# A change to a kernel

A Trainium2 kernel in raw Bass. Each change is traced through the code before it is run; then its result is given, and at the end why.

## The inputs

From the reference program:

~~~python
D_MODEL = 1024
BATCH = 1
SEQ = 256
DEPTH = 2
DEC_BATCH = 8
DEC_SEQ = 1
PAST_LEN = 2048
PAGE_SIZE = 128
GLA_HEADS = 4
GLA_DK = D_MODEL // 2 // GLA_HEADS
GLA_DV = D_MODEL // GLA_HEADS
GLA_RANK = 16
GLA_NORMALIZER = 16.0
GLA_CHUNK = 64
ATT_HEADS = 16
ATT_KV_HEADS = 4
ATT_DH = D_MODEL // ATT_HEADS
IDX_HEADS = 8
IDX_DH = 64
TOPK_MAX = 256
ATT_QBLK = 32
N_BUCKETS = 32
MAX_DISTANCE = 128
N_EXPERTS = 64
TOP_K = 8
N_GROUPS = 8
TOPK_GROUPS = 4
EXPERT_FF = 256
SHARED_FF = 256
ROUTE_SCALE = 2.5
MOE_BLK = 128
EPS = 1e-6
N_GLA_LAYERS = (DEPTH + 1) // 2
N_DSA_LAYERS = DEPTH // 2
kernel_name = 'gla_dsa_moe_hybrid_step'
~~~

The reference program's inputs, by name, type and shape:

~~~text
x_prompt: float32 [1, 256, 1024]
x_sample: float32 [8, 1, 1024]
c_prompt: float32 [1, 1024]
c_sample: float32 [8, 1024]
state_gla: float32 [1, 8, 4, 128, 256]
cache_k: float32 [1, 160, 128, 4, 64]
cache_v: float32 [1, 160, 128, 4, 64]
cache_idx_k: float32 [1, 160, 128, 64]
page_table: int32 [8, 16]
rel_bias: float32 [32, 16]
w_ada: float32 [2, 1024, 6144]
b_ada: float32 [2, 6144]
norm_mix: float32 [2, 1024]
norm_ffn: float32 [2, 1024]
norm_final: float32 [1024]
gla_w_in: float32 [1, 1024, 3088]
gla_w_g2: float32 [1, 16, 512]
gla_b_g2: float32 [1, 512]
gla_gnorm: float32 [1, 256]
gla_w_out: float32 [1, 1024, 1024]
dsa_w_in: float32 [1, 1024, 2120]
dsa_idx_ln_g: float32 [1, 64]
dsa_idx_ln_b: float32 [1, 64]
dsa_w_out: float32 [1, 1024, 1024]
moe_w_router: float32 [2, 1024, 64]
moe_router_bias: float32 [2, 64]
moe_w_gate: float32 [2, 64, 1024, 256]
moe_w_up: float32 [2, 64, 1024, 256]
moe_w_down: float32 [2, 64, 256, 1024]
shared_w_gate: float32 [2, 1024, 256]
shared_w_up: float32 [2, 1024, 256]
shared_w_down: float32 [2, 256, 1024]
~~~

## The kernel

This version passes the check below. Parts that the changes do not touch are left out, as marked.

~~~python
from contextlib import ExitStack
import math
import numpy as np
import concourse.bass as bass
from concourse import mybir
from concourse.bass import IndirectOffsetOnAxis, ds
F32 = mybir.dt.float32
BF16 = mybir.dt.bfloat16
I32 = mybir.dt.int32
U32 = mybir.dt.uint32
ALU = mybir.AluOpType
ACT = mybir.ActivationFunctionType
# ... lines 13 to 15 left out
KT = D // P
SEQ, DEC = 256, 8
TOK = SEQ + DEC
TP = 3 * P
TT = 3
GH, GDK, GDV, CH = 4, 128, 256, 64
NE, TOPK, NG, TOPG, FF = 64, 8, 8, 4, 256
# ... lines 23 to 38 left out
for _name, _w in (("ident", 128), ("tri", 128), ("gmask", 128), ("slot", 64), ("fold", 9), ("gtri", 64),
                  ("valid", 3), ("pcol", 1), ("jcol", 1), ("iota", NOV), ("scanm", 256),
                  ("m16", 128), ("rev", 128), ("expand", 128), ("cau", 128), ("row", 1), ("kvsel", 4), ("ones", 1), ("ones1024", 128),
# ... lines 42 to 55 left out
def constants():
    c = {k: np.zeros((P, w), np.float32) for k, (_, w) in CONST.items()}
    p, f = np.arange(P)[:, None], np.arange(P)[None, :]
    c["ident"][:] = p == f
# ... lines 60 to 79 left out
    c["ones1024"][:] = 1 / 1024
# ... lines 81 to 118 left out
def build(nc, ins, outs):
    ctx = ExitStack()
    with ctx:
# ... lines 122 to 124 left out
        def S(name):
            if name not in sems:
                sems[name] = ctx.enter_context(nc.semaphore(name))
            return sems[name]
# ... lines 129 to 143 left out
        PS = ctx.enter_context(nc.psum_tensor("PS", [P, 8, 512], F32))
        cst = sb("cst", [P, NCONST])
        K = {k: cst[:, o:o + w] for k, (o, w) in CONST.items()}
        ring = sb("ring", [P, WS, 3, THIRD])
        xT = sb("xT", [P, KT, TOK])
        hT = sb("hT", [P, KT, TP])
# ... lines 150 to 185 left out
        def bank(i, n=512):
# ... lines 187 to 219 left out
        def item_ready(eng, item):
            s, n = item
            eng.wait_ge(S(f"slot_loaded{s}"), 48 * n)
# ... lines 223 to 242 left out
        it_ada = [plan(3), None]
        it_gla = []
        for n_ada in (2, 2, 1, 0):
            it_gla += plan(1)
            it_ada[0] += plan(n_ada)
        it_gout = plan(2)
        it_sh = [plan(1)[0], None]
        after = [(it_sh[0][0] + i) % WS for i in range(1, WS)]
        it_ada[1] = plan(4, at=after)
# ... lines 252 to 258 left out
        it_ada[1] += plan(4, at=[sa, sd, sb_, sc_])
# ... lines 260 to 298 left out
        def pe_setup():
            pe.wait_ge(S("setup_in"), N_SETUP)
            pe.wait_ge(S("c_silu"), 1)
            for k in range(KT):
                m = pe.transpose(PS[:, 0, 16 * k:16 * k + 9], crow2[0:9, k * P:(k + 1) * P], K["ident"][0:9, 0:9])
            m = pe.transpose(PS[:, 1, 0:48], vrow[0:48, :], K["ident"][0:48, 0:48])
            pe.wait_ge(S("page_rep"), 1)
            pe.transpose(PS[:, 1, 160:168], ptx[0:DEC, :], K["ident"][0:DEC, 0:DEC])
            m = pe.transpose(PS[:, 1, 64:160], brow[0:96, :], K["ident"][0:96, 0:96])
            m.then_inc(S("front_pe"), 1)
            pe.wait_ge(S("x_in"), 48)
            for t in range(TT):
                n = P if t < 2 else DEC
                for half in range(2):
                    for k in range(4):
                        m = pe.transpose(PS[:, 2 + 2 * t + half, k * P:k * P + n],
                                         xrow[0:n, t, (4 * half + k) * P:(4 * half + k + 1) * P], K["ident"][0:n, 0:n])
# ... lines 316 to 320 left out
        def dve_setup():
            dv(dve.memset(cT[:], 0.0))
            dv(dve.memset(hT[:], 0.0))
# ... lines 324 to 349 left out
        def sp_ada(l, items=range(8)):
            for i in items:
                if l and i >= 4:
                    load_wide(it_ada[l][i], ins["w_ada"][l], 768 * i)
                else:
                    load_item(it_ada[l][i], [ada_src(l, 3 * i + t) for t in range(3)])
        def sp_ada_head():
            s, _ = it_ada[0][2]
            for t in range(2):
                sp.dma_start(ring[:, s, t, :], ada_src(0, 6 + t)[:, 0, :]).then_inc(S(f"slot_loaded{s}"), 16)
        def sp_ada_head_last():
            s, _ = it_ada[0][2]
            sp.wait_ge(S(f"slot_loaded{s}"), 32)
            sp.dma_start(ring[:, s, 2, :], ada_src(0, 8)[:, 0, :]).then_inc(S(f"slot_loaded{s}"), 16)
        def pe_ada_sum(l, i, banks, thirds=range(3), used=True):
            item = it_ada[l][i]
            s, _ = item
            for t in thirds:
                u, _, width, ks = ada_third(l, 3 * i + t)
                w = ring[:, s, t, :].rearrange("p (k n) -> p k n", n=width)
                q = width // 4
                for kk, k in enumerate(ks):
                    for g in range(4):
                        m = pe.matmul(PS[32 * g:32 * g + 32, banks[u], 0:q], cT[:, k, :], w[:, kk, q * g:q * g + q],
                                      start=(k == 0), stop=(k == KT - 1), skip_group_check=True)
                if ks[-1] == KT - 1 and t < 2:
                    m.then_inc(S("front_pe"), 1)
            if used:
                m.then_inc(S(f"slot_used{s}"), 1)
        def pe_ada_turn(u, b):
            pe.wait_ge(S("mod_rows"), u + 1)
            if u:
                pe.wait_ge(S("mod_T"), u)
            n, c0 = (2, 512) if u == 4 else (4, 0)
            for j in range(n):
                m = pe.transpose(PS[:, b, P * j:P * j + P], mrow[:, c0 + P * j:c0 + P * j + P], K["ident"])
            m.then_inc(S("mod_fold"), 1)
        ADA_SUMS = {0: 8, 1: 9, 3: 10}
        def act_ada_sum(u, b):
# ... lines 389 to 391 left out
            else:
                item = it_ada[l][(t0 + n) // 3 - 1]
# ... lines 394 to 400 left out
        def dve_ada_unit(u, b):
            l, _, _, c0, width = ADA_UNITS[u]
            n, f0 = width // 512, c0 // P
            dve.wait_ge(S("mod_fold"), u + 1)
            dve.tensor_tensor(modT2[:, l, f0:f0 + 4 * n, :].rearrange("p (g j) c -> p j g c", j=n),
                              PS[:, b, 0:P * n].rearrange("p (j g c) -> p j g c", j=n, g=4)[:, :, :, 0:9],
                              bc(bT[:, 48 * l + f0:48 * l + f0 + 4 * n].rearrange("p (g j) -> p j g", j=n), 3, 9), ALU.add).then_inc(S("mod_T"), 1)
        def late_rows(i):
            if i < 6:
                return kvt[:, 0:3]
            if i < 7:
                return hT[:, 4:7, 0:2 * P]
            return ring[:, it_ada[1][7][0], 0, 0:768].rearrange("p (a n) -> p a n", a=3)
        def pe_late_rows(i, b, b2=None):
            s, _ = it_ada[1][i]
            item_ready(pe, it_ada[1][i])
            for t in range(3):
                for kk in range(2):
                    for g in range(4):
                        m = pe.matmul(PS[32 * g:32 * g + 32, (b2 or b + 1) if t == 2 else b, 256 * (t % 2):256 * (t % 2) + 256],
                                      cT[:, 2 * g + kk, :], wide(s)[:, 2 * g + kk, 256 * t:256 * t + 256],
                                      start=(kk == 0), stop=(kk == 1), skip_group_check=True)
# ... lines 423 to 431 left out
        def pe_late_fold(i, b, c0):
            s, _ = it_ada[1][i]
            pe.wait_ge(S("mod_rows"), i + 2)
            for j in range(6):
                m = pe.matmul(PS[:, b, c0 + 16 * j:c0 + 16 * j + 9], late_rows(i)[:, j // 2, P * (j % 2):P * (j % 2) + P], K["fold"],
                              start=True, stop=True)
            m.then_inc(S("mod_fold"), 1)
            if i == 7:
                pe.wait_ge(S("mod_fold"), 9)
                pe.sem_inc(S(f"slot_used{s}"), 1)
        def dve_late(i, b, c0):
            dve.wait_ge(S("mod_fold"), i + 2)
            dve.tensor_tensor(modT2[:, 1, 6 * i:6 * i + 6, :], PS[:, b, c0:c0 + 96].rearrange("p (k c) -> p k c", c=16)[:, :, 0:9],
                              bc(bT[:, 48 + 6 * i:54 + 6 * i], 2, 9), ALU.add).then_inc(S("mod_T"), 1)
        norm_sq = arena[:, 0:KT * TOK].rearrange("p (k t) -> p k t", k=KT)
        XSQ = [0, 1, 9, 25, 33]
        COLS = [slice(0, P), slice(P, TOK)]
        def act_norm(n, sqbuf, b, between=None):
            if n % 2:
                for k in range(KT):
                    act.wait_ge(S("mix_added"), 8 * ((n - 1) // 2) + k + 1)
                    act.activation(sqbuf[:, k, :], xT[:, k, :], ACT.Square).then_inc(S("x_sq"), 1)
            elif n:
                for h in range(2):
                    for k in range(KT):
                        act.wait_ge(S("ffn_added"), 16 * (n // 2 - 1) + 8 * h + k + 1)
                        act.activation(sqbuf[:, k, COLS[h]], xT[:, k, COLS[h]], ACT.Square).then_inc(S("x_sq"), 1)
                for h in range(2):
                    act.wait_ge(S("x_ms"), n + (n // 2 - 1) + h + 1)
                    act.activation(rstd[:, COLS[h]], PS[:, b + h, COLS[h]], ACT.Sqrt, bias=K["eps"]).then_inc(S("x_rms"), 1)
                return
            else:
                act.wait_ge(S("x_new"), n + 1)
                act.activation(sqbuf[:], xT[:], ACT.Square).then_inc(S("x_sq"), 1)
            if between is not None:
                between()
            act.wait_ge(S("x_ms"), n + n // 2 + 1)
            act.activation(rstd[:], PS[:, b, 0:TOK], ACT.Sqrt, bias=K["eps"]).then_inc(S("x_rms"), 1)
        def pe_norm(n, sqbuf, b):
            if n:
                for h in range(2):
                    for k in range(KT):
                        pe.wait_ge(S("x_sq"), XSQ[n] + 8 * h + max(k, 3 * (1 - h)) + 1)
                        m = pe.matmul(PS[:, b + h, COLS[h]], K["ones1024"], sqbuf[:, k, COLS[h]], start=(k == 0), stop=(k == KT - 1))
                    m.then_inc(S("x_ms"), 1)
                return
            for k in range(KT):
                pe.wait_ge(S("x_sq"), XSQ[n] + (k + 1 if n else 1))
                m = pe.matmul(PS[:, b, 0:TOK], K["ones1024"], sqbuf[:, k, :], start=(k == 0), stop=(k == KT - 1))
            m.then_inc(S("x_ms"), 1)
        def pe_warm(n):
            for _ in range(n):
# ... lines 484 to 490 stand in the diff
            if n % 2 == 0 and n:
                for h in range(2):
                    dve.wait_ge(S("x_rms"), n + (n // 2 - 1) + h + 1)
                    ins_ = dve.reciprocal(rstd[:, COLS[h]], rstd[:, COLS[h]])
                dv(ins_)
                return
            dve.wait_ge(S("x_rms"), n + n // 2 + 1)
            dv(dve.reciprocal(rstd[:], rstd[:]))
        def dve_rms_all(n):
            dve_rms(n)
            dv(dve.tensor_tensor(hT[:, :, 0:TOK], xT[:], bc(rstd[:], 1, KT), ALU.mult))
        def dve_mod_scale(l, part):
            modT = modT2[:, l]
            scale = modT[:, 24 * part + 8:24 * part + 16, :]
            v0 = (VROW["ffn"] if part else VROW["mix"]) + 8 * l
            dv(dve.tensor_scalar(modA[:], scale, 1.0, None, ALU.add))
            dv(dve.tensor_tensor(modA[:], modA[:], bc(vT[:, v0:v0 + 8], 2, 9), ALU.mult))
        def dve_modulate(l, part):
            shift = modT2[:, l, 24 * part:24 * part + 8, :]
            dv(dve.tensor_tensor(hT[:, :, SEQ:TOK], hT[:, :, SEQ:TOK], modA[:, :, 1:9], ALU.mult))
            dve.tensor_tensor(hT[:, :, SEQ:TOK], hT[:, :, SEQ:TOK], shift[:, :, 1:9], ALU.add)
            for k in range(KT):
                dve.tensor_scalar(hT[:, k, 0:SEQ], hT[:, k, 0:SEQ], modA[:, k, 0:1], shift[:, k, 0:1],
                                  ALU.mult, ALU.add).then_inc(S("h_ready"), 1)
        def dve_norm(n, l, part, b):
            shift = modT2[:, l, 24 * part:24 * part + 8, :]
            tail = hT[:, :, SEQ:TOK]
            def scaled(k):
                return dve.scalar_tensor_tensor(out=hT[:, k, 0:SEQ], in0=xT[:, k, 0:SEQ], scalar=modA[:, k, 0:1],
# ... lines 520 to 529 left out
        def act_shift(n, l, part):
            shift = modT2[:, l, 24 * part:24 * part + 8, :]
            for k in range(KT):
                act.wait_ge(S("h_scaled"), KT * (n - 1) + k + 1)
                act.activation(hT[:, k, 0:SEQ], hT[:, k, 0:SEQ], ACT.Identity, bias=shift[:, k, 0:1]).then_inc(S("h_ready"), 1)
# ... lines 535 to 557 left out
        on = [ring[:, it_gout[0][0], 2, D * T:D * T + D] for T in range(2)] + [hT.rearrange("p k t -> p (k t)")[:, 2 * D:2 * D + GDV]]
# ... lines 559 to 581 left out
        def pe_gla():
            pe.wait_ge(S("small_in"), 32)
            for k in range(KT):
                pe_chunk(0, k)
                m = pe.matmul(PS[0:16, 0, 0:TOK], wg1[:, k, :], hT[:, k, 0:TOK], start=(k == 0), stop=(k == KT - 1))
# ... lines 587 to 591 left out
            pe.wait_ge(S("mod_T"), 1)
            for m_ in range(24):
                item = it_gla[m_ // 6]
                if m_ % 6 == 0:
                    item_ready(pe, item)
# ... lines 597 to 604 left out
                for k in range(KT):
                    m = pe.matmul(PS[:, b, 0:TOK], w8_[:, k, (m_ % 6) * P:(m_ % 6 + 1) * P], hT[:, k, 0:TOK],
# ... lines 607 to 611 left out
                if m_ == 1:
                    pe.wait_ge(S("softplus"), 1)
                    item_ready(pe, it_ada[0][2])
                    pe_ada_sum(0, 2, GLA_SUM, (2,))
                if m_ in (3, 5, 9, 11, 13):
                    i = {3: 3, 5: 4, 9: 5, 11: 6, 13: 7}[m_]
                    if i == 6:
                        pe_ada_turn(1, 6)
                    item_ready(pe, it_ada[0][i])
                    pe_ada_sum(0, i, GLA_SUM)
                if m_ == 15:
                    pe_ada_turn(2, 6)
                    pe.wait_ge(S("mod_T"), 3)
# ... lines 625 to 629 left out
        def pe_gla_core(step):
            if step == 0:
                for T in range(2):
                    for j in range(8):
                        m = pe.transpose(PS[:, 2 + 2 * T + j // 4, (j % 4) * P:(j % 4 + 1) * P], pT[:, 8 + j, T * P:(T + 1) * P], K["ident"])
                    m.then_inc(S("gla_pe"), 1)
                for h in range(GH):
                    q = slice(64 * (h % 2), 64 * (h % 2) + DEC)
                    pe.matmul(PS[q, 6, (h // 2) * P:(h // 2 + 1) * P], pT[:, 4 + h, SEQ:TOK], K["ident"], start=True, stop=True)
                    for v in range(2):
                        m = pe.matmul(PS[q, 7, (h // 2) * GDV + v * P:(h // 2) * GDV + (v + 1) * P], pT[:, 8 + 2 * h + v, SEQ:TOK], K["ident"], start=True, stop=True)
                m.then_inc(S("gla_pe"), 1)
            elif step == 1:
                pe.wait_ge(S("gla_dve"), GD["v_tok"] + 2)
                for T in range(2):
                    for h in range(GH):
                        m = pe.transpose(PS[:, 4 + T, h * P:(h + 1) * P], kd[:, h, T * P:(T + 1) * P], K["ident"])
# ... lines 647 to 679 left out
        def pe_within(T):
            b0 = 2 if T else 6
            for h in range(GH):
                m = pe.matmul(PS[:, b0 + h // 2, (h % 2) * GDV:(h % 2 + 1) * GDV], attS[:, T, h, :], vtok[:, T, h * GDV:(h + 1) * GDV],
                              start=(h % 2 == 0), stop=False, skip_group_check=True)
        def pe_across(c):
# ... lines 686 to 688 left out
            for h in range(GH):
                m = pe.matmul(PS[q, b0 + h // 2, (h % 2) * GDV:(h % 2 + 1) * GDV], qb[:, h, c * CH:(c + 1) * CH], Sst[(c - 1) % 2][:, h, :],
                              start=False, stop=True, skip_group_check=True)
            m.then_inc(S("across"), 1)
        def pe_gla_rest():
            pe_outer(3)
            pe.wait_ge(S("proj_act"), 8)
            for h in range(GH):
                pe.matmul(PS[32 * h:32 * h + 32, 0, 0:GDV], K["expand"][64:P, 0:32], cst[64:P, 0:GDV], start=True, stop=False, skip_group_check=True)
# ... lines 698 to 710 left out
            pe_warm(3)
            pe.wait_ge(S("on_ready"), 3)
            for v in range(2):
                m = pe.transpose(PS[:, 1, v * P:(v + 1) * P], on[2][:, v * P:(v + 1) * P], K["ident"])
# ... lines 715 to 723 left out
        def pe_sample_o(b):
            pe.wait_ge(S("sstate"), b + 1)
            for h in range(GH):
                m = pe.matmul(PS[32 * h:32 * h + DEC, 0, 0:GDV], qm[:, h, b, :], sbuf[b % NS][:, h, :], start=False, stop=(b == DEC - 1),
                              skip_group_check=True)
            m.then_inc(S("so"), 1)
        def pe_turn_on(T, half, b, ready):
# ... lines 731 to 733 left out
            for j in range(4):
                m = pe.transpose(PS[:, b, j * P:(j + 1) * P], on[T][:, (4 * half + j) * P:(4 * half + j + 1) * P], K["ident"])
            m.then_inc(S("on_turned"), 1)
        def pe_out_proj(items, src, n):
            for k in range(KT):
                item = items[k // 4]
                if k % 4 == 0:
                    item_ready(pe, item)
# ... lines 742 to 744 left out
                for kk in range(KT):
                    m = pe.matmul(PS[:, 4 + k % 4, 0:TOK], w3[:, kk, (k % 2) * P:(k % 2 + 1) * P], src[:, kk, :],
                                  start=(kk == 0), stop=(kk == KT - 1))
# ... lines 748 to 755 left out
        def dve_out_proj(n):
            if n == 0:
                dve.memset(hT[:, :, TOK:TP], 0.0)
            dve.wait_ge(S("mod_T"), 8 if n else 3)
# ... lines 760 to 765 left out
        def dve_gla():
# ... lines 767 to 769 left out
            for m_ in range(16):
# ... lines 771 to 787 left out
                if m_ == 12:
# ... lines 789 to 795 left out
                    dve_ada_unit(1, 6)
            dve_ada_unit(2, 6)
# ... lines 798 to 879 left out
        def act_gla():
# ... lines 881 to 883 left out
            for h in range(GH):
                ins_ = act.activation(Lg[:, h, :], PS[:, 4 + h, 0:TOK], ACT.Exp, bias=nb[:, h:h + 1], scale=-1.0)
            ac(ins_)
            act.activation(Lg, Lg, ACT.Ln, bias=K["ones"][:, 0:1], scale=1.0).then_inc(S("softplus"), 1)
            act.wait_ge(S("softplus"), 1)
            act.activation(eg, Lg[:, :, SEQ:TOK], ACT.Exp, scale=-1 / 16)
            act.wait_ge(S("gla_dve"), GD["dL"] + 1)
            act.activation(qe, dL, ACT.Exp, scale=-1 / 16).then_inc(S("exps"), 1)
            act.activation(ke, dL, ACT.Exp, scale=1 / 16).then_inc(S("exps"), 1)
            act.wait_ge(S("gla_dve"), GD["dE"] + 1)
            act.activation(dL, dL, ACT.Exp, scale=1 / 16).then_inc(S("exps"), 1)
            act.activation(cL, cL, ACT.Exp, scale=-1 / 16).then_inc(S("exps"), 1)
# ... lines 896 to 902 left out
            for T in range(TT):
# ... lines 904 to 906 left out
                if T < 2:
# ... lines 908 to 911 left out
                    act.activation(oms[:, 0:GH], oms[:, 0:GH], ACT.Sqrt, bias=K["eps"], scale=1 / GDV).then_inc(S("o_rms"), 1)
                else:
                    act.wait_ge(S("so"), DEC)
                    ac(act.activation(on[2], PS[:, 0, 0:GDV], ACT.Square, accum_out=oms[:, 0:1]))
                    act.activation(oms[:, 0:1], oms[:, 0:1], ACT.Sqrt, bias=K["eps"], scale=1 / GDV).then_inc(S("o_rms"), 1)
# ... lines 917 to 985 left out
        eT = arena[:, 0:TP]
        accS = xgT[0].rearrange("p k c -> p (k c)")[0:104, 0:256]
        wr = mrow[:, 0:KT * NE].rearrange("p (k e) -> p k e", k=KT)
        rb = mrow[:, 512:512 + NE]
        hrow_d = [nc.dram_tensor(f"h_rows{l}", (TOK, D), F32, kind="Internal").ap() for l in range(2)]
        PER = dict(route_w=32, logits=1, hrow_T=3, hrow_sb=3, route_exp=1, sh_gu=1, mask=1, place=1,
                   sh_h=1, nch=1, base=1, places=1, QR_T=1, OV=1,
                   over_T=1, sh_silu=1, hrow_out=48, acc=1, lists=7, sel=7, sel_used=7, sh_acc=1)
# ... lines 994 to 1009 left out
        def sp_router(l):
# ... lines 1011 to 1014 left out
            sp.dma_start(wr, ins["moe_w_router"][l].rearrange("(k p) e -> p k e", p=P)).then_inc(S("route_w"), 16)
# ... lines 1016 to 1024 left out
        def sp_experts(l):
# ... lines 1026 to 1030 left out
            sp.wait_ge(S("lists"), PER["lists"] * l + 7)
# ... lines 1032 to 1037 left out
                    load_expert(it_ex[l][u][0], e, l, M(l, f"over_loaded{u}"))
            sp.wait_ge(M(l, "y"), n2 * 2 + NE)
        def route_pe(eng, l, name):
            eng.wait_ge(S("route_pe"), PER["route_pe"] * l + RP[name] + 1)
        def route_dve(eng, l, name):
            eng.wait_ge(S("route_dve"), PER["route_dve"] * l + RD[name] + 1)
        NEXT_SUM = {3: 0, 4: 2}
        def pe_route(l):
# ... lines 1046 to 1056 stand in the diff
                for half in range(2):
                    for k in range(4):
                        m = pe.transpose(PS[0:n, 1 + 2 * T + half, k * P:(k + 1) * P], hT[:, 4 * half + k, T * P:T * P + n], K["ident"])
# ... lines 1060 to 1066 stand in the diff
            m.then_inc(S("route_pe"), 1)
            turn_h(1)
            turn_h(2)
            s = it_sh[l][0]
            wd2 = ring[:, s, 2, :].rearrange("p (k n) -> p k n", k=2)
            def shared_in(t, j, ks=range(KT)):
                for k in ks:
# ... lines 1074 to 1091 stand in the diff
                    m = pe.matmul(PS[:, 1, T * NE:(T + 1) * NE], (triB if T2 == T else onesB)[:], Mb[:, T2, :], start=(T2 == 0), stop=(T2 == T))
# ... lines 1093 to 1115 stand in the diff
            m = pe.matmul(PS[0:NE, 5, 480:481], K["tri"][0:NE, 0:NE], nch[0:NE, :], start=True, stop=True)
            m.then_inc(S("route_pe"), 1)
            route_dve(pe, l, "sh_h")
            for T in range(TT):
                m = pe.transpose(PS[0:NE, 6, T * P:(T + 1) * P], Qall[:, T, 0:NE], K["ident"])
                m = pe.transpose(PS[0:NE, 7, T * P:(T + 1) * P], Rall[:, T, 0:NE], K["ident"])
# ... lines 1122 to 1129 stand in the diff
                    for j in range(2):
                        pe.matmul(PS[:, 2 * T + j, :], hsS[:, kk, T * P:(T + 1) * P], wd2[:, kk, 512 * j:512 * j + 512],
                                  start=(kk == 0), stop=(kk == 1), skip_group_check=True)
                for j in range(4):
                    m = pe.matmul(PS[32 * j:32 * j + DEC, 4, 0:256], hsS[:, kk, SEQ:TOK], wd2[:, kk, 256 * j:256 * j + 256],
                                  start=(kk == 0), stop=(kk == 1), skip_group_check=True)
# ... lines 1136 to 1141 stand in the diff
                m = pe.matmul(PS[:, 6, T * NOV:(T + 1) * NOV], QT[0:NE, T, :], OV[0:NE, :], start=True, stop=False)
                m = pe.matmul(PS[:, 6, T * NOV:(T + 1) * NOV], K["ones1024"][0:NE, :], OVc[0:NE, :], start=False, stop=True)
                m = pe.matmul(PS[:, 6, 128 + T * NOV:128 + (T + 1) * NOV], RT[0:NE, T, :], OV[0:NE, :], start=True, stop=True)
            m = pe.matmul(PS[0:1, 6, 256:256 + NOV], K["pcol"][0:NE, :], OV[0:NE, :], start=True, stop=True)
            m = pe.matmul(PS[0:1, 6, 304:305], K["ones"][0:NE, :], nch[0:NE, :], start=True, stop=True)
            m.then_inc(S("route_pe"), 1)
        LIST_IN = {0: 1, 1: 2, 2: 3, 4: 4, 5: 5, 7: 6}
        LIST_COL = {1: 256, 3: 326, 4: 396}
# ... lines 1150 to 1153 left out
        def pe_between(l, n):
# ... lines 1155 to 1160 left out
            else:
                if n in (2, 4):
                    pe.wait_ge(S("lists"), PER["lists"] * l + LIST_IN[n])
                pe_lists(l, LIST_IN[n])
        def pe_bank6(l, n):
            if n == 4:
                pe.wait_ge(S("over_sb"), l + 1)
            elif n in (2, 6, 8):
                pe.wait_ge(S("lists"), PER["lists"] * l + LIST_IN[n - 1] + 1)
        def pe_lists(l, i):
            pe.wait_ge(S("sel"), PER["sel"] * l + i + 1)
            for m2 in range(7 * i, 7 * i + 7):
                for T in range(TT):
                    m = pe.matmul(list_at(i)[:, 10 * (m2 - 7 * i):10 * (m2 - 7 * i) + 10].rearrange("p (b c) -> p b c", c=5), Sel[:, T, m2 - 7 * i, :],
                                  MV[:, 2 * m2:2 * m2 + 2, T, :], start=(T == 0 and i not in LIST_COL), stop=(T == TT - 1), skip_group_check=True)
            m.then_inc(S("sel_used"), 1)
        def pe_turn_half(l, m, src, nth, half):
# ... lines 1178 to 1182 left out
            for k in range(4):
                ins_ = pe.transpose(PS[:, 6, k * P:(k + 1) * P], xv[:, 4 * half + k, :], K["ident"])
            ins_.then_inc(M(l, "tx"), 1)
        def pe_add(oh, rows, parts):
            for c in parts:
                T, j = c // 2, c % 2
                for y in rows:
                    if c < 4:
                        ins_ = pe.matmul(PS[:, c, :], oh[:, T * P:(T + 1) * P], y[:, 512 * j:512 * j + 512],
                                         start=False, stop=True, skip_group_check=True)
                        continue
                    for j in range(4):
                        ins_ = pe.matmul(PS[32 * j:32 * j + DEC, 4, 0:256], oh[:, SEQ:TOK], y[:, 256 * j:256 * j + 256],
                                         start=False, stop=True, skip_group_check=True)
            return ins_
        def pe_add_pair(l, m, par, parts):
# ... lines 1199 to 1203 left out
            if 4 in parts and isinstance(m, int) and m < 4:
                pe.wait_ge(S("lists"), PER["lists"] * l + (2, 4, 5, 6)[m])
# ... lines 1206 to 1208 left out
        def pe_body(l, i, n, h2, u, s, wsem, wval, over):
# ... lines 1210 to 1220 left out
            for k in range(KT):
                for half in range(2):
                    m = pe.matmul(PS[64 * half:64 * half + 64, 5, 0:256].rearrange("p (g n) -> p g n", g=2), rows[:, k, CAP * b:CAP * b + CAP],
                                  gu[:, :, k, half * P:(half + 1) * P], start=(k == 0), stop=(k == KT - 1), skip_group_check=True)
# ... lines 1225 to 1234 left out
            pe.transpose(PS[:, 5, 256:384], hm[b], K["ident"]).then_inc(M(l, "th"), 1)
# ... lines 1236 to 1241 left out
            pe.wait_ge(M(l, "hT"), n + 1)
            if not isinstance(n, int) or n >= 1:
                pe.wait_ge(M(l, "ysb"), n)
            for kk in range(2):
                for j in range(2):
                    m = pe.matmul(PS[64 * j:64 * j + 64, 7, :], hTt[b][:, kk * CAP:(kk + 1) * CAP],
                                  ring[:, s, 2, kk * D + 512 * j:kk * D + 512 * j + 512], start=(kk == 0), stop=(kk == 1), skip_group_check=True)
# ... lines 1249 to 1256 left out
        def main_and_overflow(eng, l, body, between=None):
# ... lines 1258 to 1265 left out
            eng.wait_ge(S("lists"), PER["lists"] * l + 7)
# ... lines 1267 to 1287 left out
        def pe_combine(l):
            pe.wait_ge(S("acc_row0"), 2 * l + 1)
            for k in range(KT):
                m = pe.transpose(PS[:, k // 4, P * (k % 4):P * (k % 4) + P], ysb[0][:, k * P:(k + 1) * P], K["ident"])
# ... lines 1292 to 1294 left out
            for k in range(KT):
                q = slice(32 * (k // 2), 32 * (k // 2) + DEC)
                m = pe.transpose(PS[:, 4 + k // 2, DEC * (k % 2):DEC * (k % 2) + DEC], accS[q, P * (k % 2):P * (k % 2) + P], K["ident"][q, q])
            m.then_inc(S("acc_T"), 1)
            pe.wait_ge(S("acc_row0"), 2 * l + 2)
            for k in range(KT):
                m = pe.transpose(PS[:, 2 + k // 4, P * (k % 4):P * (k % 4) + P], ysb[1][:, k * P:(k + 1) * P], K["ident"])
# ... lines 1302 to 1310 left out
        def dve_route(l):
            for b in range(2):
                dve.memset(xg[b], 0.0)
            dve.memset(gidx, 0)
            dve.tensor_tensor_scan(iot, K["ones"].broadcast_to([P, TOK]), K["ones"].broadcast_to([P, TOK]), -1.0, ALU.mult, ALU.add)
            dve.tensor_copy(MV[:, :, :, 0], bc(K["pcol"].broadcast_to([P, TT]), 1, NB))
            for T in range(TT):
                dve.memset(MV[:, :, T, 1:2], float(T + 1))
            f = lambda a: a.rearrange("p t e -> p (t e)")
# ... lines 1320 to 1326 stand in the diff
            dve.sem_inc(S("route_dve"), 1)
            for j in range(24):
                ins_ = dve.max(gm[:, j, :], f(sel)[:, 8 * j:8 * j + 8])
            dv(ins_)
            dv(dve.tensor_tensor(gs, gm[:, :, 0], gm[:, :, 1], ALU.add))
            g3 = gs.rearrange("p (t g) -> p t g", g=8)
            v4 = lambda a: a.rearrange("p t (g h) -> p t g h", g=8)
            dv(dve.tensor_tensor(v4(c1), bc(g3, 2, 8), bc(g3, 3, 8), ALU.is_gt))
# ... lines 1335 to 1367 left out
            if l == 0:
                dve_ada_unit(3, 3)
            route_pe(dve, l, "base")
            dv(dve.tensor_copy(base[0:NE, :], PS[0:NE, 5, 480:481]))
            dv(dve.tensor_scalar(OVc[0:NE, :], K["iota"][0:NE, :], base[0:NE, :], None, ALU.is_ge))
            dv(dve.tensor_scalar(OVb[0:NE, :], K["iota"][0:NE, :], base[0:NE, :], None, ALU.subtract))
            route_dve(dve, l, "nch")
            dv(dve.scalar_tensor_tensor(out=OV[0:NE, :], in0=OVb[0:NE, :], scalar=nch[0:NE, :], in1=OVc[0:NE, :], op0=ALU.is_lt, op1=ALU.mult))
            dv(dve.tensor_scalar(OVb[0:NE, :], OVb[0:NE, :], 1.0, -1024.0 * CAP, ALU.add, ALU.mult))
            dv(dve.tensor_tensor(OVc[0:NE, :], OVb[0:NE, :], OV[0:NE, :], ALU.mult))
            route_pe(dve, l, "QR_T")
# ... lines 1379 to 1385 stand in the diff
            dve.tensor_copy(Qall[:, :, NE:NB], PS[:, 6, 0:TT * NOV].rearrange("p (t e) -> p t e", e=NOV))
            dve.tensor_copy(Rall[:, :, NE:NB], PS[:, 6, 128:128 + TT * NOV].rearrange("p (t e) -> p t e", e=NOV))
            dve.tensor_copy(eid[0:1, :], PS[0:1, 6, 256:256 + NOV])
            dv(dve.tensor_scalar(nprf[0:1, :], PS[0:1, 6, 304:305], 0.5, 0.25, ALU.mult, ALU.add))
            dve.tensor_scalar(npr[0:1, :], nprf[0:1, :], 1.0, None, ALU.max).then_inc(S("over_sb"), 1)
            dve_split(NE, NB)
        def dve_sel(l, i):
            if i:
# ... lines 1394 to 1398 left out
        def dve_list(l, i):
# ... lines 1400 to 1410 left out
            dve.scalar_tensor_tensor(out=gidx[:, g], in0=t1[:, g], scalar=-128.0, in1=t3[:, g],
                                     op0=ALU.add, op1=ALU.add).then_inc(S("lists"), 1)
# ... lines 1413 to 1480 left out
            dve.wait_ge(S("ffn_added"), 2 * KT * (l + 1))
            dve.sem_inc(S("x_new"), 1)
        def act_combine(l):
            act.wait_ge(S("acc"), 3 * l + 2)
            act.copy(ysb[0].rearrange("p (b n) -> p b n", b=2), PS[:, 0:2, :]).then_inc(S("acc_row0"), 1)
            act.wait_ge(S("acc"), 3 * l + 3)
            act.copy(ysb[1].rearrange("p (b n) -> p b n", b=2), PS[:, 2:4, :]).then_inc(S("acc_row0"), 1)
# ... lines 1488 to 1494 stand in the diff
                act.copy(hrow[0:n, T, :], PS[0:n, 1 + 2 * T:3 + 2 * T, :].rearrange("p b n -> p (b n)")).then_inc(S("hrow_sb"), 1)
                act.wait_ge(S("hrow_sb"), PER["hrow_sb"] * l + (T + 1))
                act.dma_start(hrow_d[l][T * P:T * P + n, :], hrow[0:n, T, :]).then_inc(S("hrow_out"), 16)
            if l == 0:
                act_ada_sum(3, 0)
            route_pe(act, l, "sh_gu")
            act.activation(sgS, PS[:, 4:6, 0:TOK], ACT.Silu).then_inc(S("sh_silu"), 1)
            if l == 0:
                act_ada_sum(4, 2)
        def act_experts(l):
            def body(i, n, h2, u, over):
# ... lines 1506 to 1511 left out
                act.copy(hTt[b], PS[:, 5, 256:384]).then_inc(M(l, "hT"), 1)
# ... lines 1513 to 1529 left out
        def pool_experts(l):
            def all_lists():
                pool.wait_ge(S("lists"), PER["lists"] * l + 7)
            pool.wait_ge(S("lists"), PER["lists"] * l + 1)
# ... lines 1534 to 1610 left out
        A2.append(hT[:, 0:4, 0:2 * P])
# ... lines 1612 to 1642 left out
        def sp_dsa():
# ... lines 1644 to 1654 left out
            sp.wait_ge(S("mod_T"), 5)
# ... lines 1656 to 1692 left out
        def pe_tile(j):
# ... lines 1694 to 1696 left out
            if j in (0, 5, 11):
                item_ready(pe, item)
# ... lines 1699 to 1705 left out
            for k in range(KT):
                if j == 0:
                    pe_chunk(2, k)
                if kind in ("q", "ki"):
                    for r in range(2):
                        c0 = 512 if kind == "ki" else 256 * r + 64 * g
                        m = pe.matmul(PS[64 * r:64 * r + 64, tile_bank(j), 0:TOK], w[:, k, c0:c0 + 64],
                                      hT[:, k, 0:TOK], start=(k == 0), stop=(k == KT - 1), skip_group_check=True)
                    continue
                c0 = P * g if kind == "qi" else 512 + P * g
                m = pe.matmul(PS[:, tile_bank(j), 0:TOK], w[:, k, c0:c0 + P], hT[:, k, 0:TOK], start=(k == 0), stop=(k == KT - 1))
# ... lines 1717 to 1720 left out
        def pe_dsa():
            pe_warm(7)
# ... lines 1723 to 1730 left out
            for k in range(KT):
                m = pe.matmul(PS[0:IH, 4, 0:TOK], wide_a(s)[:, k, 576:584], hT[:, k, 0:TOK], start=(k == 0), stop=(k == KT - 1))
# ... lines 1733 to 1736 left out
            for r in range(2):
                q = slice(64 * r, 64 * r + 64)
                for o in range(2):
                    m = pe.matmul(PS[64 * o:64 * o + 64, 6 + r, 0:32], K["ident"][q, q], qiT[q, :, SEQ:TOK], start=True, stop=True)
# ... lines 1741 to 1743 left out
            for T in range(2):
                pe.transpose(PS[:, 4, 8 * T:8 * T + 8], wiT[0:IH, T * P:(T + 1) * P], K["ident"][0:IH, 0:IH])
# ... lines 1746 to 1757 left out
            def turn_keys(c):
                for u in range(4):
                    for t in range(4):
                        for o in range(2):
                            m = pe.matmul(PS[64 * o:64 * o + 64, 4 + u, t * P:(t + 1) * P], raw[u][:, o, 256 * c + 64 * t:256 * c + 64 * t + 64], K["ident"], start=(t == 0), stop=True, skip_group_check=True)
                m.then_inc(S("keys_T"), 1)
            def score_keys(c):
                pe.wait_ge(S("relu"), 5 + c)
                for u in range(4):
                    m = pe.matmul(PS[32 * u:32 * u + 32, c, :], Qidx[:, u, :], KTc[c % 2][:, u, :], start=True, stop=True, skip_group_check=True)
# ... lines 1768 to 1777 left out
            for u in range(4):
                m = pe.matmul(PS[32 * u:32 * u + 32, 4, 0:1], Qidx[:, u, :], kin2[:, u:u + 1], start=True, stop=True, skip_group_check=True)
# ... lines 1780 to 1783 left out
            for c in range(16):
                for o in range(2):
                    pe.matmul(PS[64 * o:64 * o + 64, 5, 0:P], Bm[:, 15 - c + 64 * o:79 - c + 64 * o], Rl[:, P * c:P * c + P],
                              start=(c == 0), stop=(c == 15), skip_group_check=True)
            for o in range(2):
                m = pe.matmul(PS[64 * o:64 * o + 64, 5, P:P + 1], Bm[:, 64 * o:64 * o + 64], rself, start=True, stop=True, skip_group_check=True)
            m.then_inc(S("dsa_pe"), 1)
            for j in range(5, 15):
# ... lines 1792 to 1794 left out
                elif j == 12:
                    pe_late_fold(4, 1, 256)
# ... lines 1797 to 1801 left out
            pe_late_fold(5, 3, 256)
            pe_tile(16)
            pe.wait_ge(S("dproj_act"), 16)
            pe.wait_ge(S("mod_T"), 7)
# ... lines 1806 to 1811 left out
            def logits(it):
# ... lines 1813 to 1816 left out
                for g in range(4):
                    dst = PS[:, g // 2, 256 * (g % 2):256 * (g % 2) + 2 * P] if T else PS[:, it % 2, P * g:P * g + P]
                    pe.matmul(dst, qT[r, (kv // 2) * 4 + g, T * P:(T + 1) * P], kT[r, kv // 2, 0:P * (T + 1)],
                              start=(g % (2 if T else 4) == 0), stop=False, skip_group_check=True)
                if it == 0:
                    pe.wait_ge(S("Mb"), 64)
                if T:
                    for b in range(2):
                        m = pe.matmul(bank(b), K["rev"], Mb_[:, 4 * kv + 2 * b:4 * kv + 2 * b + 2, :], start=False, stop=True, skip_group_check=True)
                else:
                    m = pe.matmul(bank(it % 2), K["rev"], Mb_[:, 4 * kv:4 * kv + 4, P:2 * P], start=False, stop=True, skip_group_check=True)
                m.then_inc(S("asc"), 1)
            def turn_probs(it):
# ... lines 1830 to 1833 left out
                for st in range(T + 1):
                    for g in range(4):
                        m = pe.transpose(PS[:, 4 + 2 * b2 + st, g * P:(g + 1) * P], A2[it % 3][:, g, st * P:(st + 1) * P], K["ident"])
# ... lines 1837 to 1852 left out
            for T in range(2):
                for i in range(2):
                    pe.transpose(PS[:, 4, 256 * T + P * i:256 * T + P * i + P], kT[:, i, T * P:(T + 1) * P], K["ident"])
                    pe.transpose(PS[:, 5, 256 * T + P * i:256 * T + P * i + P], vTt[:, i, T * P:(T + 1) * P], K["ident"])
                pe.transpose(PS[:, 6, 64 * T:64 * T + 64], kiT[0:64, T * P:(T + 1) * P], K["ident"][0:64, 0:64])
            for i in range(2):
                pe.transpose(PS[0:DEC, 7, P * i:P * i + P], kT[:, i, SEQ:TOK], K["ident"])
                pe.transpose(PS[0:DEC, 7, 256 + P * i:256 + P * i + P], vTt[:, i, SEQ:TOK], K["ident"])
            pe.transpose(PS[0:DEC, 6, 128:192], kiT[0:64, SEQ:TOK], K["ident"][0:64, 0:64]).then_inc(S("dsa_pe"), 1)
# ... lines 1862 to 1873 left out
            for h in range(2):
                for g in range(2):
                    m = pe.transpose(PS[:, 1, (2 * h + g) * P:(2 * h + g + 1) * P], OHt[:, h, 4 * g:4 * g + 4, :].rearrange("p b n -> p (b n)"), K["ident"])
            m.then_inc(S("dsa_pe"), 1)
            pe.wait_ge(S("kg_in"), 16 * 16)
            def turn_rows(b):
                if b >= 4:
                    pe.wait_ge(S("krow_sb"), b - 3)
                for Pq in range(2):
                    for h in range(2):
                        m = pe.transpose(PS[:, 4 + (b + 1) % 4, (2 * Pq + h) * P:(2 * Pq + h + 1) * P], Kg[:, h, b, P * Pq:P * Pq + P], K["ident"])
# ... lines 1885 to 1887 left out
            pe_late_fold(6, 4, 256)
            dve_at(pe, "Qs")
            pe.wait_ge(S("ohb_sb"), 1)
            for b in range(DEC):
                if b == 1:
                    pe.wait_ge(S("mod_T"), 8)
# ... lines 1894 to 1896 left out
                for Pq in range(2):
                    m = pe.matmul(PS[:, 0, 0:257], Qs[:, Pq, b * P:(b + 1) * P], KTs[b % 4][:, Pq, :], start=(b == 0 and Pq == 0), stop=False, skip_group_check=True)
                m.then_inc(S("klogit"), 1)
            for g in range(2):
                for h in range(2):
                    pe.matmul(PS[:, 0, P * h:P * h + P], RB[:, g, :], OHb[:, h, g, :], start=False, stop=False, skip_group_check=True)
                pe.matmul(PS[:, 0, 256:257], RB[:, g, :], DC["dist0"], start=False, stop=False, skip_group_check=True)
            pe.matmul(PS[:, 0, 255:257], K["m16"], selm, start=False, stop=True, skip_group_check=True).then_inc(S("dsa_pe"), 1)
# ... lines 1905 to 1907 left out
            pe_warm(3)
            dve_at(pe, "sprob")
            for h in range(2):
                m = pe.transpose(PS[:, 2, P * h:P * h + P], Sx[:, P * h:P * h + P], K["ident"])
            m.then_inc(S("dsa_pe"), 1)
            pe.matmul(PS[0:DEC, 3, 0:P], selfP, K["ident"], start=True, stop=True).then_inc(S("dsa_pe"), 1)
# ... lines 1914 to 1916 left out
            for b in range(DEC):
                pe.matmul(sums(b), Pn[0:DEC, AH * b:AH * (b + 1)], v8[0:DEC, :], start=(b < 4), stop=False, skip_group_check=True)
            pe.wait_ge(S("pt_sb"), 1)
            pe.wait_ge(S("vg_in"), 16 * 16)
            for h in range(2):
                for b in range(DEC):
                    m = pe.matmul(sums(b), PT[:, h, AH * b:AH * (b + 1)], Vg[:, h, b, :], start=False, stop=(h == 1), skip_group_check=True)
# ... lines 1924 to 1926 left out
            pe_warm(3)
            dve_at(pe, "osel")
            for b8 in range(2):
                m = pe.transpose(PS[:, 0, b8 * P:(b8 + 1) * P], Osel[:, b8 * P:(b8 + 1) * P], K["ident"])
# ... lines 1931 to 1933 left out
        def dve_dsa():
# ... lines 1935 to 2029 left out
            dve_late(4, 1, 256)
# ... lines 2031 to 2050 left out
            dve_late(5, 3, 256)
# ... lines 2052 to 2106 left out
            dve_late(6, 4, 256)
# ... lines 2108 to 2131 left out
        def act_dsa():
# ... lines 2133 to 2141 left out
            def key_relu(c):
                act.activation(Rl.rearrange("p (g r t) -> p t g r", r=8, t=16)[:, 4 * c:4 * c + 4], bank(c).rearrange("p (t g r) -> p t g r", t=4, r=8),
                               ACT.Relu, scale=IDH ** -0.5).then_inc(S("krelu"), 1)
            def relu(h):
# ... lines 2146 to 2148 left out
                act.activation(rl[h % 2], PS[:, h % 4, 0:384], ACT.Relu, scale=IDH ** -0.5).then_inc(S("relu"), 1)
# ... lines 2150 to 2166 left out
            act.activation(rself, PS[:, 4, 0:1], ACT.Relu, scale=IDH ** -0.5).then_inc(S("krelu"), 1)
            def exps(it):
                n = P * (it // 4 + 1)
                act.wait_ge(S("nmax"), it + 1)
                for g in range(4):
                    a = A2[it % 3][:, g, 0:n]
                    ins_ = act.activation(a, a, ACT.Exp, bias=nm[it % 2][:, g:g + 1], accum_out=rs[it % 2][:, g:g + 1])
# ... lines 2174 to 2223 left out
            act.activation(Sx[:, 0:257], PS[:, 0, 0:257], ACT.Exp, bias=mxn[:, 3:4], scale=DH ** -0.5, accum_out=mxn[:, 1:2]).then_inc(S("sexp"), 1)
# ... lines 2225 to 2243 left out
        def pe_final():
            pe_warm(6)
            for T in range(TT):
# ... lines 2247 to 2249 left out
                for k in range(KT):
                    m = pe.transpose(PS[0:n, 2 + 2 * T + k // 4, (k % 4) * P:(k % 4 + 1) * P], fin[:, k, T * P:T * P + n], K["ident"])
# ... lines 2252 to 2284 left out
        def _(pe_):
            pe_setup()
            pe_bias()
            item_ready(pe, it_ada[0][0])
            pe_ada_sum(0, 0, {0: 0})
            pe_norm(0, norm_sq, 3)
            item_ready(pe, it_ada[0][1])
            pe_ada_sum(0, 1, {0: 0})
            pe.wait_ge(S(f"slot_loaded{it_ada[0][2][0]}"), 32)
            pe_ada_sum(0, 2, {0: 0}, (0, 1), False)
            pe_ada_turn(0, 2)
# ... lines 2296 to 2299 left out
            pe_norm(2, norm_sq, 0)
# ... lines 2301 to 2304 left out
            pe_norm(4, norm_sq, 0)
            pe_final()
        @block.vector
        def _(dve_):
# ... lines 2309 to 2313 left out
            dve_ada_unit(0, 2)
            dve.wait_ge(S("mod_T"), 1)
# ... lines 2316 to 2325 left out
            dve_norm(3, 1, 1, 0)
            dve_route(1)
            dve_combine(1, dve_experts(1))
            dve_final()
        @block.scalar
        def _(act_):
            act_setup()
# ... lines 2333 to 2339 stand in the diff
            act_combine(0)
# ... lines 2341 to 2347 stand in the diff
            act_experts(1)
            act_combine(1)
            act_norm(4, norm_sq, 0)
            act_final()
        @block.gpsimd
        def _(pool_):
            pool_bias()
# ... lines 2355 to 2391 left out
~~~

## The check

Each version is built for the chip and then run in the instruction-level simulator with its race detector on. The run must end, and the outputs must be finite and agree with the reference within bounds. A version can fail by a data race, a semaphore race, a deadlock, NaN or inf, wrong values, a read of memory that it has not written, or a refusal by the build. The simulator fills memory that was never written with NaN and refuses most reads of bytes that still belong to an earlier tile.

## Change 1, to the kernel above

~~~diff
--- before.py
+++ after.py
@@ -484,7 +484,7 @@
                 pe.matmul(PS[:, 7, 0:256], K["ones1024"], cst[:, 0:256], start=True, stop=True)
         def pe_norm_tile(n, k):
             pe.wait_ge(S("x_sq"), XSQ[n] + k + 1)
-            m = pe.matmul(PS[:, 0, 0:TOK], K["ones1024"], norm_sq[:, k, :], start=(k == 0), stop=(k == KT - 1), skip_group_check=True)
+            m = pe.matmul(PS[:, 1, 0:TOK], K["ones1024"], norm_sq[:, k, :], start=(k == 0), stop=(k == KT - 1), skip_group_check=True)
             if k == KT - 1:
                 m.then_inc(S("x_ms"), 1)
         def dve_rms(n):
@@ -1046,11 +1046,12 @@
             if l:
                 pe_late_rows(7, 5)
             else:
-                pe_warm(7)
+                item_ready(pe, it_ada[1][0])
+                pe_ada_sum(1, 0, NEXT_SUM)
             pe.wait_ge(S("route_w"), PER["route_w"] * l + 32)
             for k in range(KT):
                 pe_chunk(2 * l + 1, k)
-                m = pe.matmul(PS[0:NE, 0, 0:TOK], wr[:, k, :], hT[:, k, 0:TOK], start=(k == 0), stop=(k == KT - 1))
+                m = pe.matmul(PS[0:NE, 7, 192:192 + TOK], wr[:, k, :], hT[:, k, 0:TOK], start=(k == 0), stop=(k == KT - 1))
             m.then_inc(S("route_pe"), 1)
             def turn_h(T):
                 n = P if T < 2 else DEC
@@ -1060,7 +1061,7 @@
                 m.then_inc(S("route_pe"), 1)
             turn_h(0)
             if l:
-                pe_late_fold(7, 7, 256)
+                pe_late_fold(7, 0, 256)
             pe.wait_ge(S("route_exp"), PER["route_exp"] * l + 1)
             for T in range(TT):
                 m = pe.transpose(PS[:, 7, T * NE:(T + 1) * NE], eT[0:NE, T * P:(T + 1) * P], K["ident"][0:NE, 0:NE])
@@ -1074,18 +1075,12 @@
                     m = pe.matmul(PS[:, 4 + 2 * t + j, 0:TOK], third(s, t)[:, k, j * P:(j + 1) * P], hT[:, k, 0:TOK], start=(k == 0), stop=(k == KT - 1))
                 return m
             if l == 0:
-                pe.wait_ge(S("hrow_sb"), 1)
-                item_ready(pe, it_ada[1][0])
-                pe_ada_sum(1, 0, NEXT_SUM)
+                item_ready(pe, it_ada[1][1])
+                pe_ada_sum(1, 1, NEXT_SUM)
             pe.wait_ge(S("hrow_sb"), PER["hrow_sb"] * l + 3)
             item_ready(pe, it_sh[l])
-            if l == 0:
-                shared_in(0, 0, range(4))
-                item_ready(pe, it_ada[1][1])
-                pe_ada_sum(1, 1, NEXT_SUM)
-            else:
-                shared_in(0, 0)
-                shared_in(0, 1)
+            shared_in(0, 0)
+            shared_in(0, 1)
             route_dve(pe, l, "mask")
             for T in range(TT):
                 for T2 in range(T + 1):
@@ -1093,23 +1088,17 @@
             for T in range(TT):
                 m = pe.matmul(PS[0:NE, 2, 0:1], Mb[:, T, :], onesB[:, 0:1], start=(T == 0), stop=(T == TT - 1))
             m.then_inc(S("route_pe"), 1)
+            shared_in(1, 0)
+            pe_lists(l, 0)
             if l == 0:
-                shared_in(0, 0, range(4, KT))
-                shared_in(0, 1, range(4))
-                pe_lists(0, 0)
-                shared_in(0, 1, range(4, KT))
-                pe.wait_ge(S("lists"), 1)
-                shared_in(1, 0)
                 route_dve(pe, 0, "nch")
                 item_ready(pe, it_ada[1][2])
                 pe_ada_sum(1, 2, NEXT_SUM)
-            else:
-                shared_in(1, 0)
-                pe_lists(l, 0)
             shared_in(1, 1).then_inc(S("route_pe"), 1)
             if l == 0:
                 item_ready(pe, it_ada[1][3])
                 pe_ada_sum(1, 3, NEXT_SUM)
+                pe.wait_ge(S("lists"), 1)
                 pe_ada_turn(3, 3)
             pe.wait_ge(S("sh_silu"), PER["sh_silu"] * l + 1)
             route_dve(pe, l, "nch")
@@ -1122,8 +1111,7 @@
             m.then_inc(S("route_pe"), 1)
             pe.wait_ge(S("lists"), PER["lists"] * l + 1)
             if l == 0:
-                pe_ada_turn(4, 0)
-                pe.wait_ge(S("mod_T"), 5)
+                pe_ada_turn(4, 5)
             pe.matmul(PS[:, 4, 256:466].rearrange("p (a n) -> p a n", a=2), K["ident"], hT[:, 0:2, TOK:TOK + 105], start=True, stop=True, skip_group_check=True)
             for kk in range(2):
                 for T in range(2):
@@ -1136,6 +1124,7 @@
             m.then_inc(S("sh_acc"), 1)
             pe.wait_ge(S("sh_acc"), PER["sh_acc"] * l + 1)
             pe.sem_inc(S(f"slot_used{s}"), 1)
+            pe.wait_ge(S("mod_T"), 8 if l else 5)
             route_dve(pe, l, "OV")
         def pe_over(l):
             for T in range(TT):
@@ -1320,7 +1309,7 @@
             route_pe(dve, l, "e_T")
             dve.tensor_scalar(s_, PS[:, 7, 0:192].rearrange("p (t e) -> p t e", e=NE), 1.0, None, ALU.add).then_inc(S("route_dve"), 1)
             if l:
-                dve_late(7, 7, 256)
+                dve_late(7, 0, 256)
             route_dve(dve, l, "e")
             dv(dve.reciprocal(s_, s_))
             dv(dve.tensor_tensor(sel, s_, bc(rb, 1, TT), ALU.add))
@@ -1379,7 +1368,7 @@
             dve.tensor_copy(QT[0:NE], PS[0:NE, 6, 0:384].rearrange("p (t c) -> p t c", c=P))
             dve.tensor_copy(RT[0:NE], PS[0:NE, 7, 0:384].rearrange("p (t c) -> p t c", c=P)).then_inc(S("route_dve"), 1)
             if l == 0:
-                dve_ada_unit(4, 0)
+                dve_ada_unit(4, 5)
             dve_sel(l, 1)
         def dve_over(l):
             route_pe(dve, l, "over_T")
@@ -1488,7 +1477,7 @@
         def act_route(l):
             act.copy(eT[0:NE, TOK:TP], hT[0:NE, 0, TOK:TP])
             route_pe(act, l, "logits")
-            act.activation(eT[0:NE, 0:TOK], PS[0:NE, 0, 0:TOK], ACT.Exp, scale=-1.0).then_inc(S("route_exp"), 1)
+            act.activation(eT[0:NE, 0:TOK], PS[0:NE, 7, 192:192 + TOK], ACT.Exp, scale=-1.0).then_inc(S("route_exp"), 1)
             for T in range(TT):
                 n = P if T < 2 else DEC
                 route_pe(act, l, f"hrow_T{T}")
@@ -2333,7 +2322,7 @@
             act_norm(0, norm_sq, 3)
             act_ada_sum(0, 0)
             act_gla()
-            act_norm(1, norm_sq, 0)
+            act_norm(1, norm_sq, 1)
             act_shift(1, 0, 1)
             act_route(0)
             act_experts(0)
@@ -2341,7 +2330,7 @@
             act_norm(2, norm_sq, 0)
             act_shift(2, 1, 0)
             act_dsa()
-            act_norm(3, norm_sq, 0)
+            act_norm(3, norm_sq, 1)
             act_shift(3, 1, 1)
             act_late_rows(7, 5)
             act_route(1)
~~~

### Trace

1. Hunks in order.
 - `pe_norm_tile`: sum moves from bank 0 to bank 1.
 - `pe_route` start: for l=0, `pe_warm(7)` becomes `item_ready` and `pe_ada_sum(1, 0, NEXT_SUM)`. Logits move from bank 0 to bank 7, columns 192:456.
 - `pe_late_fold(7, ...)`: bank 7 becomes bank 0.
 - l=0 ada items 0 and 1 move earlier; the `hrow_sb` wait of 1 goes; `shared_in` is no longer split.
 - After the mask matmuls: `shared_in(1, 0)` then `pe_lists(l, 0)` for both layers; the `lists` wait of 1 moves to just before `pe_ada_turn(3, 3)`.
 - `pe_ada_turn(4, 0)` becomes `(4, 5)`; the `mod_T` wait moves behind the shared accumulation.
 - DVE: `dve_late(7, 0, 256)`, `dve_ada_unit(4, 5)`.
 - ACT: Exp reads bank 7 at 192; `act_norm` 1 and 3 read bank 1.

2. Norm bank. The last bank-1 writers printed before norm 1 are the `on[2]` transposes in `pe_gla_rest`, whose copy feeds `src` of the projection. The tail of that path is left out. The reader is `act_norm(1, norm_sq, 1)`, and `x_ms` orders it after the last tile. The next bank-1 write is `turn_h(0)`, after `pe_chunk` and the logits; `h_scaled`/`h_ready` come from DVE work that follows `x_rms`. Writer and reader agree on the bank.

3. Logits width. 192 + 264 = 456, within 512, so one bank. Does the e transpose at 0:192 meet ACT's read? PE waits `route_exp` of l+1, which the Exp raises, before the transposes. Before that, bank 7 held out-projection tile k=7; its DVE read gives `mix_added`, then `x_sq`, the norm and `h_ready`. Closed.

4. Unit 3 in bank 0 for l=0. `NEXT_SUM = {3: 0, 4: 2}`. Eight thirds of unit 3 would be items 0, 1 and thirds 0, 1 of item 2; `ada_third` is left out, but `front_pe` with `t < 2` fits this. Bank 0 must keep partial sums from before the logits until item 2. Which writes come between? Logits go to bank 7, `turn_h` to 1–6, e to 7, `shared_in(0, .)` to 4 and 5, mask matmuls to 1 and 2, `shared_in(1, 0)` to 6. None to bank 0, so the group's bits survive. `mrow` holds `wr` until the logits; `act_ada_sum(3, 0)` comes after ACT's hrow copies, hence after the logits.

5. Unit 4 in bank 2. Item 2's third 2 starts there. Earlier contents are hrow T=0 (covered by `hrow_sb` of 3) and the count `PS[0:NE, 2, 0:1]`, read by DVE for `nch`. `route_dve(pe, 0, "nch")` stands before `pe_ada_sum(1, 2, ...)`. Closed.

6. List 0. Its bank, `list_at(0)`, is left out. For l=1 the order `shared_in(1, 0)`, `pe_lists`, `shared_in(1, 1)`, QR transposes (banks 6, 7), then the `lists` wait is unchanged, so the list is not in banks 5, 6 or 7 if that order is safe. The wait ahead of `pe_ada_turn(3, 3)` would suit bank 3. Nothing printed contradicts it.

7. Late fold for l=1. `pe_late_rows(7, 5)` fills banks 5 and 6; `turn_h(2)` overwrites them after the fold, which waits `mod_rows` of 9, so ACT has read them. Fold goes to bank 0 at 256:352 and DVE reads it in `dve_late(7, 0, 256)`. Next bank-0 write is the shared accumulation, after `route_dve "sh_h"`, later on DVE. Closed. `mod_T` of 8 for l=1 was reached in the attention, so that wait blocks nothing.

8. Cycles. ACT for l=0: logits, hrow copies, `act_ada_sum(3, 0)`, then `sh_gu`. PE finishes unit 3 before `shared_in(1, 1)`, needing no `sh_silu`. Turn 3 needs `mod_rows` of 4 from ACT, turn 4 needs 5 from `act_ada_sum(4, 2)` after Silu; PE waits Silu first. No cycle shows. SP's load order for the ada items is left out.

9. Turn 4 in bank 5. It writes columns 0:256 on all partitions. Who else uses bank 5? `shared_in(0, 1)` at 0:264 is read by Silu, and PE has waited `sh_silu`. The other is the base: `PS[0:NE, 5, 480:481]`, written by `K["tri"]` matmul and read by `dve.tensor_copy(base[0:NE, :], PS[0:NE, 5, 480:481])`. Is that read ordered before the turn?

10. PE after the base matmul: `route_dve "sh_h"`, six transposes into 6 and 7, `route_pe` increment, `lists` of 1, then `pe_ada_turn(4, 5)` with `mod_rows` of 5 and `mod_T` of 4. DVE: `dve_ada_unit(3, 3)` raises `mod_T` to 4, then waits base, then copies base, then several ops, then waits `QR_T`. `sh_h` must precede that `QR_T` wait, since PE needs it before raising `QR_T`; the printed run from `dve_ada_unit(3, 3)` to `QR_T` has no such product, so `sh_h` is earlier still, ahead of the base copy. `lists` of 1 is needed before turn 3, which `dve_ada_unit(3, 3)` consumes, so it too is earlier. `mod_rows` of 5 comes from ACT, which waits on PE only as far as printed.

11. So no wait of PE follows DVE's base copy before the turn writes bank 5. Columns differ (0:256 against 480), but partitions 0–63 are shared, and the Trainium skill's PSUM page says two engines in one bank and quadrant collide even at disjoint columns. Formerly turn 4 went to bank 0, and no bank-5 write stood there. The copy usually runs during the six transposes, so a collision in time is only possible, but the order is missing on every schedule.

12. The strongest finding is the unordered PE write and DVE read of bank 5 in layer 0. Data stay correct where timing is kind, so values would agree; a detector that works by ordering per bank should report it. The left-out list bank and load order are lesser doubts. The forecast is a race on bank 5.

Verdict before the run: it fails with a data race (chance of passing: 34 in 100).

### Result

The version failed with a data race.

~~~text
PsumBankConflict: PSUM bank conflict (core 0): PE WRITE(PS) and the earlier DVE READ(PS) both use PSUM bank 5, partitions 0-31, and nothing orders them: the earlier instruction is DVE instruction #270 and engine PE is only synchronized with DVE instructions through #269.
Prior Instruction I-5097 : DVE TensorCopy wait:S[route_pe]>=8 out=[dt.float32@arena_set+15158:[[17088, 64], [1, 1]]] in=[dt.float32@PS_set+3040:[[4096, 64], [1, 1]]]  update:S[dve_chain]++1
Current Instruction I-1431 :  PE Matmult wait:S[mod_T]>=4 out=[dt.float32@PS_set+2560:[[4096, 128], [1, 128]]] in=[dt.float32@cst_set:[[1599, 128], [1, 128]], dt.float32@mrow_set+512:[[768, 128], [1, 128]]] start_tensor_calc=True stop_tensor_calc=True is_transpose=True tile_size=(128, 128) tile_position=(0, 0) 
~~~

## Trying a fix

Step 11 found it: the PE write at PS+2560 is turn 4 in bank 5, and DVE #270, the `base` copy at PS+3040, is unwaited. A wait for `OV`, likely raised by DVE's `RT` copy before `dve_ada_unit(4, 5)`, must precede the turn.

~~~diff
--- before.py
+++ after.py
@@ -1112,4 +1112,5 @@
             pe.wait_ge(S("lists"), PER["lists"] * l + 1)
             if l == 0:
+                route_dve(pe, l, "OV")
                 pe_ada_turn(4, 5)
             pe.matmul(PS[:, 4, 256:466].rearrange("p (a n) -> p a n", a=2), K["ident"], hT[:, 0:2, TOK:TOK + 105], start=True, stop=True, skip_group_check=True)
~~~

The `OV` count follows the base copy in DVE order, so the turn is ordered behind that read. DVE needs only `QR_T`, already raised by PE, to reach it, and its unit 4 read comes later, so no cycle should form. The `OV` index is left out. Layer 1 was never reached: its norm in bank 1, fold in bank 0 and logits in bank 7 may still hide a conflict or a wrong value. Chance of passing: 77 in 100.

The patched version passed the check.

The run confirms that the wait orders the turn behind DVE's base copy and that layer 1 holds in the simulator; the patched version was not run on a chip. The patch cures the fault. The turn and the shared matmuls behind it now wait for the `QT` and `RT` copies too, so that overlap is given up. A turn placed behind the function's closing `OV` wait is another candidate, untested; the turn's own waits for `mod_rows` of 5 and `mod_T` of 4 would have to stay ahead of the shared matmuls, which write banks 2 and 3, and the `mod_T` wait of 5, which now stands before that `OV` wait, would have to move behind the turn, since DVE raises that count only after reading the turn's result. Which increment is `OV` was inferred. "DVE needs only `QR_T`" passes over its own `route_dve(dve, l, "nch")` wait.

## Why change 1 failed

The rule that decides the case is that of the Trainium skill's PSUM page: two engines are kept apart per bank and 32-partition quadrant, not per address. A semaphore that DVE raises before a read gives PE no order against that read.

Before the change `pe_ada_turn(4, 0)` wrote bank 0, and PE wrote nothing in bank 5 between the base matmul and its wait for `OV`, which follows DVE's base copy.

A run on a chip could go wrong: the page gives `PSUM_COLLISION` and wrong reads where the accesses coincide. How often these would coincide is not run.

The trace in hindsight. The forecast before the first run was right. Steps 9 to 11 decided it and hold: bank 5 still held the base count, and none of PE's printed waits before the turn follows DVE's copy.

Step 4's list of writes leaves out `pe_lists(l, 0)`, but "None to bank 0" holds: the first kernel also ran that list while unit 3's sum was open in bank 0. Its unit layout was inferred, since `ada_third` and `ADA_UNITS` are left out. Step 9's list of bank 5's users leaves out `turn_h(2)`, which transposes into banks 5 and 6; PE's `hrow_sb` wait of 3 covers ACT's copy of it, so the finding stands. Step 5's read for `nch`, step 6's list bank, step 7's place of `sh_h` and step 8's load order rest on left-out lines. The patched version keeps those arrangements and passes, which settles for the simulator that they do no harm.

To carry over. When a PE write is moved to another PSUM bank, list the last read and the last write of VectorE and of ScalarE anywhere in that bank and quadrant, at other columns too, and check that PE's waits put the moved write after each; a semaphore raised just before such an access on the same engine does not cover it.
